# A change to a kernel

A Trainium2 kernel in Tile for eight cores. Each change is traced through the code before it is run; then its result is given, and at the end why.

## The inputs

From the reference program:

~~~python
D_MODEL = 1024
BATCH = 1
SEQ = 512
DEPTH = 2
DEC_BATCH = 1
DEC_SEQ = 256
PAST_LEN = 128
GRID_W = 64
N_EVEN = (DEPTH + 1) // 2
N_ODD = DEPTH // 2
S5_WIDTH = D_MODEL // 2
S5_GROUP = 16
S5_GROUPS = S5_WIDTH // S5_GROUP
S5_STATE = 64
DT_MIN = 1e-3
DT_MAX = 1e-1
NA_HEAD_DIM = 64
NA_HEADS = (D_MODEL // 2) // NA_HEAD_DIM
NA_WIDTH = NA_HEADS * NA_HEAD_DIM
NA_ROWS_MAX = 8
NA_COLS = 16
EVEN_IN = S5_WIDTH + 3 * NA_WIDTH
EVEN_MIX = S5_WIDTH + NA_WIDTH
GQA_HEAD_DIM = 64
GQA_HEADS = D_MODEL // GQA_HEAD_DIM
GQA_KV_HEADS = GQA_HEADS // 4
GQA_GROUP = GQA_HEADS // GQA_KV_HEADS
WINDOW = 128
BLOCK = 128
ODD_IN = (GQA_HEADS + 2 * GQA_KV_HEADS) * GQA_HEAD_DIM
ODD_MIX = GQA_HEADS * GQA_HEAD_DIM
T5_BUCKETS = 32
T5_MAX_DIST = 128
D_FF = 2816
RMS_EPS = 1e-6
NEG_INF = -1e30
kernel_name = 'hybrid_s5_natten_swa_encoder'
~~~

The reference program's inputs, by name, type and shape, before any split over the cores:

~~~text
x_prompt: bfloat16 [1, 512, 1024]
x_sample: bfloat16 [1, 256, 1024]
norm_ffn: bfloat16 [2, 2, 1024]
w_ffn_gate: bfloat16 [2, 2, 1024, 2816]
w_ffn_up: bfloat16 [2, 2, 1024, 2816]
w_ffn_down: bfloat16 [2, 2, 2816, 1024]
norm_mix: bfloat16 [2, 1024]
w_in_even: bfloat16 [1, 1024, 2048]
s5_lam_re: bfloat16 [1, 2, 32, 64]
s5_lam_im: bfloat16 [1, 2, 32, 64]
s5_log_dt: bfloat16 [1, 2, 32]
s5_b_re: bfloat16 [1, 2, 32, 64, 16]
s5_b_im: bfloat16 [1, 2, 32, 64, 16]
s5_c_re: bfloat16 [1, 2, 32, 16, 64]
s5_c_im: bfloat16 [1, 2, 32, 16, 64]
s5_d: bfloat16 [1, 512]
s5_w_glu: bfloat16 [1, 512, 512]
s5_b_glu: bfloat16 [1, 512]
na_rpb: bfloat16 [1, 8, 15, 31]
w_out_even: bfloat16 [1, 1024, 1024]
w_in_odd: bfloat16 [1, 1024, 1536]
gqa_sink: bfloat16 [1, 16]
w_out_odd: bfloat16 [1, 1024, 1024]
t5_table: bfloat16 [32, 16]
norm_final: bfloat16 [1024]
~~~

## The kernel

This version passes the check below. Parts that the changes do not touch are left out, as marked.

~~~python
import numpy as np
from concourse import mybir
import concourse.bass as bass
BF = mybir.dt.bfloat16
F16 = mybir.dt.float16
F32 = mybir.dt.float32
F32R = mybir.dt.float32r
I32 = mybir.dt.int32
AF = mybir.ActivationFunctionType
OP = mybir.AluOpType
AX = mybir.AxisListType
G8 = [list(range(8))]
D = 1024
FF = 2816
TOK = {"P": 64, "S": 32}
MAGIC = 12582912.0
ZW = 96
# ... lines 18 to 25 stand in the diff
        "s5_b_re": (None, None, a, None, None),
        "s5_b_im": (None, None, a, None, None),
        "s5_c_re": (None, None, a, None, None),
        "s5_c_im": (None, None, a, None, None),
        "s5_d": (None, a),
        "na_rpb": (None, a, None, None),
        "gqa_sink": (None, a),
        "t5_table": (None, a),
# ... lines 34 to 44 left out
def _consts():
# ... lines 46 to 50 left out
    for g in range(4):
        for ch in range(16):
            sel[g * 16 + ch, g, 112 + ch] = 1.0
    c["sel"] = sel
    sel2 = np.zeros((128, 8, 176), np.float16)
    for i in range(8):
        for ch in range(16):
            sel2[i * 16 + ch, i, 48 + ch] = 1.0
    c["sel2"] = sel2
    mp = np.full((128, 4, 32), -1e30, np.float32)
    for ct, ws in enumerate((0, 8, 24, 32)):
        for p in range(128):
            q = ct * 16 + p % 16
            st = min(max(q - 8, 0), 48)
            for j in range(32):
                if st <= ws + j < st + 16:
                    mp[p, ct, j] = 0.0
# ... lines 68 to 83 left out
    pw = np.zeros((128, 8, 9), np.float32)
    for q in range(9):
        pw[:, 0:4, q] = q
        pw[:, 4:8, q] = 8 - q
    bi = np.zeros((128, 64), np.float32)
    bi[:] = np.arange(64)
    sg = np.ones((128, 1), np.float32)
    sg[64:] = -1.0
    c["misc"] = np.concatenate([pw.reshape(128, 72), bi, sg], axis=1)
    c["mask"] = np.concatenate([mp.reshape(128, 128), ms.reshape(128, 96)], axis=1).astype(bf)
    return c
def kernel(tc, ins, outs):
    nc = tc.nc
    V, A, PE, SP = nc.vector, nc.scalar, nc.tensor, nc.sync
    consts = {k: nc.inline_tensor(v, name="cst_" + k) for k, v in _consts().items()}
    def mm(out, w, r, start, stop):
        PE.matmul(out, lhsT=w, rhs=r, start=start, stop=stop, skip_group_check=True)
    def bc(ap, shape):
        while ap.ndim < len(shape):
            ap = ap.unsqueeze(ap.ndim)
        return ap.to_broadcast(shape)
    import contextlib
    with contextlib.ExitStack() as es:
        cp = es.enter_context(tc.sbuf_pool(name="cp", bufs=1))
        wp = es.enter_context(tc.sbuf_pool(name="wp", bufs=1))
        ap_ = es.enter_context(tc.sbuf_pool(name="act", bufs=1))
        tp = es.enter_context(tc.sbuf_pool(name="tmp", bufs=2))
        pp = es.enter_context(tc.psum_pool(name="pp", bufs=1))
        ET = mybir.EngineType
        ALL = {ET.PE, ET.Activation, ET.DVE, ET.Pool, ET.SP}
        IO = {ET.Pool, ET.SP}
        cur = [None]
        def region(engines):
            if cur[0] is not None:
                cur[0].__exit__(None, None, None)
            cur[0] = None
            if engines:
                cur[0] = tc.manual_schedule(engines=engines)
                cur[0].__enter__()
# ... lines 123 to 148 stand in the diff
        def load_gu(idx):
            wg = wp.tile([128, 8, 384], BF, name="wg%d%d" % idx, tag="wg", bufs=1)
            wu = wp.tile([128, 8, 384], BF, name="wu%d%d" % idx, tag="wu", bufs=1)
            SP.dma_start(out=wg[:], in_=wslice("w_ffn_gate", idx))
            SP.dma_start(out=wu[:], in_=wslice("w_ffn_up", idx))
            return wg, wu
        gd_ = nc.dram_tensor("gated", [64], BF, kind="Internal")
        gcnt = [0]
        def gate(t):
            g = gcnt[0] % 64
# ... lines 159 to 175 stand in the diff
        ztp = su.tile([128, 8, 208], BF, name="ztp")
        zts = su.tile([128, 4, 192], BF, name="zts")
        V.memset(ztp[:], 0.0)
        V.memset(zts[:], 0.0)
        ldt = su.tile([128, 8], BF, name="ldt")
        PL.dma_start(out=ldt[:], in_=ins["s5_log_dt"][0].rearrange("d g -> (d g)").partition_broadcast(128))
        for k, key in enumerate(("s5_lam_re", "s5_lam_im")):
            PL.dma_start(out=rows[60 + 8 * k:68 + 8 * k, :].rearrange("g (h p) -> g h p", h=2), in_=ins[key][0].rearrange("d g p -> (d g) p").unsqueeze(1).to_broadcast([8, 2, 64]))
        PL.dma_start(out=rows[56:60, :].rearrange("g (j c) -> g j c", j=8), in_=ins["s5_d"][0, :].rearrange("(g c) -> g c", g=4).unsqueeze(1).to_broadcast([4, 8, 16]))
        misc = cp.tile([128, 137], F32, name="misc")
        PL.dma_start(out=misc[:], in_=consts["misc"][:, :])
# ... lines 187 to 200 stand in the diff
        mks = mk[:, 128:224].rearrange("p (a b) -> p a b", a=2)
        onehb = cp.tile([33, 512], BF, name="onehb")
        t5 = cp.tile([32, 2], BF, name="t5")
        bG = cp.tile([128, 2, 386], BF, name="bG")
        zpd = nc.dram_tensor("zpd", [128, 8 * 208], BF, kind="Internal")
        zsd = nc.dram_tensor("zsd", [128, 4 * 192], BF, kind="Internal")
        def mid_loads():
            SP.dma_start(out=bl[0:64, 0], in_=ins["s5_b_re"][0].rearrange("d g p c -> p (d g) c"))
            SP.dma_start(out=bl[64:128, 0], in_=ins["s5_b_im"][0].rearrange("d g p c -> p (d g) c"))
            SP.dma_start(out=bl[0:64, 1], in_=ins["s5_b_im"][0].rearrange("d g p c -> p (d g) c"))
            SP.dma_start(out=bl[64:128, 1], in_=ins["s5_b_re"][0].rearrange("d g p c -> p (d g) c"))
            SP.dma_start(out=crow[:, 0, :], in_=ins["s5_c_re"][0].rearrange("d g c p -> (d g c) p"))
            SP.dma_start(out=crow[:, 1, :], in_=ins["s5_c_im"][0].rearrange("d g c p -> (d g c) p"))
            SP.dma_start(out=onehb[:], in_=consts["oneh"][:, :])
            SP.dma_start(out=t5[:], in_=ins["t5_table"][:, :])
            SP.dma_start(out=mk[:], in_=consts["mask"][:, :])
            for t, c0 in enumerate((512, 1024, 0, 1536)):
                SP.dma_start(out=wie[:, :, t * 64:(t + 1) * 64], in_=ins["w_in_even"][0, :, bass.ds(pid * 64 + c0, 64)].rearrange("(k p) f -> p k f", p=128))
        def late_loads():
            for r in range(4):
                PL.dma_start(out=zts[32 * r:32 * r + 32, :, 128 - 32 * r:159 - 32 * r], in_=ins["na_rpb"][0, 0, 7 - r:11 - r, :].partition_broadcast(32))
            for c in (0, 385):
                PL.dma_start(out=bG[:, :, c], in_=ins["gqa_sink"][0, :].partition_broadcast(128), allow_slow_non_contiguous=True)
            PL.dma_start(out=sel[:], in_=consts["sel"][:, :, :])
# ... lines 225 to 249 stand in the diff
                inc = cc.remote_dma_broadcast_einops(out, inp, remote_sem=recv, **kw)
                cc.wait_inc(recv, inc, acquire=[out])
        def norm_a(s, ci, name, dt=F32):
            T = TOK[s]
            x = X[s]
            sq = tp.tile([128, 8, T], BF, name="sq" + name, tag="sq" + s, bufs=1)
            A.activation(sq[:], x[:], AF.Square)
            xg = tp.tile([128, 8, T], dt, name="xg" + name, tag="xg" + s, bufs=1)
            V.tensor_tensor(xg[:], x[:], bc(cols[:, ci * 8:ci * 8 + 8], [128, 8, T]), OP.mult)
            return sq, xg
        def norm_b(s, sx, dt, name):
            T = TOK[s]
            sq, xg = sx
            ss = psB("ss" + name, (128, T))
            for k in range(8):
                mm(ss[:], ones[:], sq[:, k, :], k == 0, k == 7)
            y = rsq(ss, [128, T], s, name)
            hn = tp.tile([128, 8, T], dt, name="hn" + name, tag="hn" + s, bufs=1)
            for h in range(2):
                V.tensor_tensor(hn[:, 4 * h:4 * h + 4], xg[:, 4 * h:4 * h + 4], y[:].unsqueeze(1).to_broadcast([128, 4, T]), OP.mult)
            return hn
        def rsq(ss, shape, s, name):
            ms = tp.tile(shape, F32, name="ms" + name, tag="ms" + s, bufs=1)
            y = tp.tile(shape, F32, name="y" + name, tag="y" + s, bufs=1)
            a = tp.tile(shape, F32, name="a" + name, tag="a" + s, bufs=1)
            V.tensor_scalar(ms[:], ss[:], 1.0 / D, 1e-6, OP.mult, OP.add)
            V.tensor_scalar(y[:].bitcast(I32), ms[:].bitcast(I32), -0.5, float(0x5f3759df), OP.mult, OP.add)
            for _ in range(2):
                V.scalar_tensor_tensor(a[:], y[:], -0.5, y[:], OP.mult, OP.mult)
                V.tensor_tensor(a[:], a[:], ms[:], OP.mult)
                V.scalar_tensor_tensor(y[:], a[:], 1.5, y[:], OP.add, OP.mult)
            return y
        def norm_ag(s, sx, dt, name):
            T = TOK[s]
            hn = norm_b(s, sx, dt, name)
            out = []
            for h in range(2):
                e_ = ap_.tile([128, 8, 4 * T], dt, name="ev%s%d" % (name, h), tag="ev%s%d" % (s, h), bufs=1)
                collective(s, e_[:], hn[:, 4 * h:4 * h + 4].rearrange("p k t -> p (k t)"), st=(0 if s == "P" else 1) + 2 * h, repeat="R p f -> S p R f")
                out.append(e_[:].rearrange("p r (k t) -> p r k t", k=4))
            return [out[k // 4][:, :, k % 4, :] for k in range(8)]
        def gu_tile(s, ev, wg, wu, send, t, nm):
            T = TOK[s]
            N = 8 * T
            if True:
                g = psA("g" + nm + str(t), (128, N))
                u = psA("u" + nm + str(t), (128, N))
                for ps, w in ((g, wg), (u, wu)):
                    for k in range(8):
                        mm(ps[:], w[:, k, :], ev[k], k == 0, k == 7)
                th = tp.tile([128, N], F32, name="th" + nm + str(t), tag="th" + s)
                A.activation(th[:], g[:], AF.Tanh, scale=0.5)
                V.scalar_tensor_tensor(th[:], th[:], 1.0, g[:], OP.add, OP.mult)
                V.scalar_tensor_tensor(send[:, :, t, :], th[:].rearrange("p (r t) -> p r t", r=8), 0.125, u[:].rearrange("p (r t) -> p r t", r=8), OP.mult, OP.mult)
        def gu_new(s, nm):
            return ap_.tile([128, 8, 3, TOK[s]], F16, name="send" + nm, tag="snd" + s, bufs=1)
        def gu_x(s, send, nm):
            T = TOK[s]
            hr = ap_.tile([128, 8, 3 * T], F16, name="hr" + nm, tag="hr" + s, bufs=1)
            collective(s, hr[:], send[:].rearrange("p r t f -> p r (t f)"), rearrange="R p S f -> S p R f")
            return hr[:].rearrange("p r (t f) -> p r t f", t=3)
        def gate_up(s, ev, wg, wu, nm):
            flush()
            send = gu_new(s, nm)
            for t in range(3):
                gu_tile(s, ev, wg[:, :, t * 128:(t + 1) * 128], wu[:, :, t * 128:(t + 1) * 128], send, t, nm)
            return gu_x(s, send, nm)
        def down_mm(s, acc, hr, wd, k0, k1):
            for kk in range(k0, k1):
                r, t = (kk // 3, kk % 3) if kk < 21 else (7, 2)
                for m in range(8):
                    mm(acc[:, m, :], wd[kk // 2][:, kk % 2, m * 128:(m + 1) * 128], hr[:, r, t, :], kk == 0 and m == 0, kk == 21)
        def wout_mm(s, acc, mix, w, r0, r1):
            for r in range(r0, r1):
                for m in range(8):
                    mm(acc[:, m, :], w[r // 4][:, r % 4, m * 128:(m + 1) * 128], mix[:, r, :], r == 0 and m == 0, r == 7)
        def finish(mmf, n, src, w, scale, ci, dt, nm, mid=None):
            acc = {s: psacc("acc" + nm + s, (128, 8, TOK[s])) for s in "SP"}
            sx = {}
            def upd(s):
                V.scalar_tensor_tensor(X[s][:], acc[s][:], scale, X[s][:], OP.mult, OP.add)
                sx[s] = norm_a(s, ci, nm + s, F32 if dt is not None else BF)
            mmf("S", acc["S"], src["S"], w, 0, n)
            upd("S")
            mmf("P", acc["P"], src["P"], w, 0, n // 2)
            if dt is not None:
                ev["S"] = norm_ag("S", sx["S"], dt, nm + "S")
            else:
                mid("S", sx["S"])
            mmf("P", acc["P"], src["P"], w, n // 2, n)
            upd("P")
            def rest():
                ev["P"] = norm_ag("P", sx["P"], dt, nm + "P")
            if dt is not None:
                pend.append(rest)
            else:
                mid("P", sx["P"])
        pend = []
# ... lines 348 to 367 stand in the diff
            keep = {"bpad", "dg", "trig", "decP", "decS", "PT1", "PT2", "Q1", "Q2", "M0"}
            def small(name, shape=(128, 8), dt=F32):
                return (cp if name in keep else su).tile(list(shape), dt, name=name)
            dtt = small("dtt")
            A.activation(dtt[:], ldt[:], AF.Exp)
            lr, li = small("lr"), small("li")
            V.tensor_tensor(lr[:], lre, dtt[:], OP.mult)
            V.tensor_tensor(li[:], lim, dtt[:], OP.mult)
            f = small("f")
            V.tensor_scalar(f[:], li[:], 1.0 / (2 * np.pi), 0.0, OP.mult, OP.add)
            NPH = 72 + 72 + 8 + 512 + 512
# ... lines 379 to 398 stand in the diff
            SINT = trig[:, 152:664].rearrange("p (a b) -> p a b", a=8)
            COST = trig[:, 664:1176].rearrange("p (a b) -> p a b", a=8)
            yield
            mag = small("mag", (128, 8, 9))
            V.tensor_tensor(mag[:], bc(lr[:], [128, 8, 9]), pw, OP.mult)
            A.activation(mag[:], mag[:], AF.Exp)
            tnh = small("tnh")
            A.activation(tnh[:], lr[:], AF.Tanh, scale=0.5)
            ar, ai = small("ar", (128, 8, 9)), small("ai", (128, 8, 9))
            V.tensor_tensor(ar[:], mag[:], cosq.rearrange("p (a b) -> p a b", a=8), OP.mult)
            V.tensor_tensor(ai[:], mag[:], sinq.rearrange("p (a b) -> p a b", a=8), OP.mult)
            decP = small("decP", (128, 8, 64))
            decS = small("decS", (128, 8, 32))
            DEC = {"P": decP, "S": decS}
# ... lines 413 to 420 stand in the diff
                V.tensor_copy(a1i[:, h:h + 4], ai[:, h:h + 4, q])
                V.tensor_copy(cs1[:, h:h + 4], cosq.rearrange("p (a b) -> p a b", a=8)[:, h:h + 4, q])
            e1, e2, nr = small("e1"), small("e2"), small("nr")
            V.tensor_scalar(e1[:], tnh[:], -1.0, 1.0, OP.mult, OP.add)
            V.reciprocal(e1[:], e1[:])
            V.scalar_tensor_tensor(e1[:], tnh[:], 2.0, e1[:], OP.mult, OP.mult)
            V.tensor_tensor(nr[:], e1[:], cs1[:], OP.mult)
            V.scalar_tensor_tensor(e2[:], sinh_, -2.0, sinh_, OP.mult, OP.mult)
            V.tensor_tensor(nr[:], nr[:], e2[:], OP.add)
            den, crr, cii, tt1 = small("den"), small("crr"), small("cii"), small("tt1")
            V.tensor_tensor(den[:], lre, lre, OP.mult)
            V.tensor_tensor(tt1[:], lim, lim, OP.mult)
            V.tensor_tensor(den[:], den[:], tt1[:], OP.add)
# ... lines 434 to 436 left out
            V.tensor_tensor(crr[:], crr[:], tt1[:], OP.add)
# ... lines 438 to 440 left out
            V.tensor_tensor(cii[:], cii[:], tt1[:], OP.subtract)
            V.scalar_tensor_tensor(cii[:], cii[:], 256.0, den[:], OP.mult, OP.mult)
            yield
            B1, B2 = bl[:, 0], small("B2", (128, 8, 16))
            V.tensor_scalar(B2[:], bl[:, 1], sgn, -1.0, OP.mult, OP.mult)
            bb1, bb2, tb = small("bb1", (128, 8, 16)), small("bb2", (128, 8, 16)), small("tb", (128, 8, 16))
            cb, cib = bc(crr[:], [128, 8, 16]), bc(cii[:], [128, 8, 16])
            V.tensor_tensor(bb1[:], B1, cb, OP.mult)
            V.tensor_tensor(tb[:], B2[:], cib, OP.mult)
            V.tensor_tensor(bb1[:], bb1[:], tb[:], OP.add)
            V.tensor_tensor(bb2[:], B2[:], cb, OP.mult)
            V.tensor_tensor(tb[:], B1, cib, OP.mult)
# ... lines 453 to 471 stand in the diff
            pw_ = psB("ptw", (128, 8, 128), F16)
            for gd in range(8):
                PE.transpose(pw_[:, gd, :], Wp[:, gd].rearrange("p a b -> p (a b)"), identh[:])
            A.copy(PT1[:], pw_[:])
            V.tensor_copy(PT2[:, :, 0:64], pw_[:, :, 64:128])
            V.tensor_scalar(PT2[:, :, 64:128], pw_[:, :, 0:64], -1.0, 0.0, OP.mult, OP.add)
            yield
            crow2 = small("crow2", (128, 128), BF)
            V.tensor_copy(crow2[:, 0:64], crow[:, 1, :])
            V.tensor_copy(crow2[:, 64:128], crow[:, 0, :])
            ptc = psB("ptc", (128, 2, 128), BF)
            PE.transpose(ptc[:, 0, :], crow[:].rearrange("p a b -> p (a b)"), identb[:])
            PE.transpose(ptc[:, 1, :], crow2[:], identb[:])
            C1 = small("C1", (128, 8, 16))
            C2 = small("C2", (128, 8, 16))
            V.tensor_scalar(C1[:].rearrange("p a b -> p (a b)"), ptc[:, 0, :], sgn, 1.0, OP.mult, OP.mult)
            V.tensor_scalar(C2[:].rearrange("p a b -> p (a b)"), ptc[:, 1, :], -1.0, 0.0, OP.mult, OP.add)
            Q1 = small("Q1", (128, 8, 9, 16), F16)
            Q2 = small("Q2", (128, 8, 9, 16), F16)
            for h in (0, 4):
                sh = [128, 4, 9, 16]
# ... lines 493 to 500 stand in the diff
                QE.tensor_tensor(qa[:], c2v, arv, OP.mult)
                QE.tensor_tensor(qb[:], c1v, aiv, OP.mult)
                QE.tensor_tensor(Q2[:, h:h + 4], qa[:], qb[:], OP.subtract)
            yield
            M0 = small("M0", (128, 4, 128), F16)
            dg = small("dg", (128, 4, 128))
            for g in range(4):
                PL.tensor_scalar(dg[:, g], identb[:], dcol[:, g:g + 1], 1.0, OP.mult, OP.mult)
            def build_m0():
                m0p = psB("m0p", (128, 4, 128))
                for g in range(4):
                    for j in range(8):
                        mm(m0p[:, g, 16 * j:128], bpad[:, g, 112 - 16 * j:240 - 16 * j], Q1[:, g, 0:8 - j].rearrange("p a b -> p (a b)"), j == 0, False)
                    for j in range(8):
                        mm(m0p[:, g, 0:16 * (j + 1)], bpad[:, 4 + g, 112 - 16 * j:240 - 16 * j], Q1[:, 4 + g, 8 - j:9].rearrange("p a b -> p (a b)"), False, j == 7)
                V.scalar_tensor_tensor(M0[:], m0p[:], 1.0 / 256, dg[:], OP.mult, OP.add)
            C5["build_m0"] = build_m0
# ... lines 518 to 524 stand in the diff
            C5.update(SINT=SINT, COST=COST, DEC=DEC, PT1=PT1, PT2=PT2, Q1=Q1, Q2=Q2, M0=M0, bP=bP, bS=bS)
        gen = s5_setup()
# ... lines 527 to 554 stand in the diff
        for _ in gen:
            pass
        finish(down_mm, 22, hr, wd, 2.0, 4, F32R, "m0")
        flush()
        region({ET.PE, ET.Pool, ET.SP})
        SINT, COST, DEC, PT1, PT2, Q1, Q2, M0, bP, bS = (C5[k] for k in ("SINT", "COST", "DEC", "PT1", "PT2", "Q1", "Q2", "M0", "bP", "bS"))
        su_cm.__exit__(None, None, None)
        mp_cm = tc.sbuf_pool(name="mp", bufs=1)
        mp = mp_cm.__enter__()
        bgh = C5["bgh"]
        def even_proj(s, ev):
            T = TOK[s]
            N = 8 * T
            p0 = psA("ep0" + s, (128, N))
            p1 = psA("ep1" + s, (128, N))
            for h in range(2):
                for ps, c in ((p1, 128), (p0, 0)):
                    for k in range(4 * h, 4 * h + 4):
                        mm(ps[:], wie32[:, k, c:c + 128], ev[k], k == 0, k == 7)
# ... lines 574 to 580 left out
            A.mul(q[:].rearrange("p (t r c) -> p t r c", t=nt, r=nr_), p0[0:64, :].rearrange("p (r t c) -> p t r c", t=nt, r=nr_), 0.125)
            V.tensor_copy(k_[:], p0[64:128, :])
            A.copy(v[:], p1[64:128, :])
            return q, k_, u, v
        S5 = {s: {} for s in "PS"}
        def s5_sel(s, u):
            T = TOK[s]
            U = S5[s]["U"] = mp.tile([128, 2, 4, T], F16, name="U" + s)
            up = psA("Up" + s, (128, 4, T))
            for g in range(4):
                for j in range(8):
                    mm(up[:, g, :], sel[:, g, 112 - 16 * j:240 - 16 * j], u[:, j, :], g == 0 and j == 0, j == 7)
            A.copy(U[:, 0], up[:])
            V.tensor_copy(U[:, 1], up[:, :, ::-1])
        def s5_v(s):
            T = TOK[s]
            U = S5[s]["U"]
            v1 = psA("V1" + s, (128, 8, T))
            v2 = psA("V2" + s, (128, 8, T))
# ... lines 600 to 662 left out
        def na_score(s, p):
            nt, kw, wss, bias = NAP[s]
            q, k_, _, _ = pr[s]
# ... lines 666 to 681 left out
        def na_vt(s):
            nt, kw, wss, bias = NAP[s]
            _, _, _, v = pr[s]
# ... lines 685 to 738 left out
        SP.dma_start(out=wglu[:], in_=ins["s5_w_glu"][0].rearrange("(r p) f -> p r f", p=128))
        woe = [wp.tile([128, 4, D], BF, name="woe%d" % h, tag="big", bufs=2) for h in range(2)]
# ... lines 741 to 743 left out
        wd = load_d((0, 1), ev["P"])
# ... lines 745 to 768 left out
        woo = [wp.tile([128, 4, D], BF, name="woo%d" % h, tag="big", bufs=2) for h in range(2)]
        def load_odd():
            gate(ev["P"][7][0:1, 0, 0:1])
            for t, src in enumerate((pid * 128, 1024 + (pid // 2) * 64, 1280 + (pid // 2) * 64)):
                w = 128 if t == 0 else 64
                o = (0, 128, 192)[t]
                SP.dma_start(out=wio[:, :, o:o + w], in_=ins["w_in_odd"][0, :, bass.ds(src, w)].rearrange("(k p) f -> p k f", p=128))
        pend.append(load_odd)
        def gqa_bias():
            t5b = ap_.tile([33, 2, 128], BF, name="t5b")
            V.memset(t5b[:], 1.0)
            V.tensor_copy(t5b[0:32], bc(t5[:], [32, 2, 128]))
            tvd = nc.dram_tensor("tvd", [2, 128, 512], BF, kind="Internal")
            for h in range(2):
                tv = psB("tv%d" % h, (128, 512))
                mm(tv[:], t5b[:, h], onehb[:], True, True)
                tvs = ap_.tile([128, 512], BF, name="tvs%d" % h, tag="tvs")
                A.copy(tvs[:], tv[:])
                nc.gpsimd.dma_start(out=tvd[h], in_=tvs[:])
                nc.gpsimd.dma_start(out=bG[:, h, 1:385], in_=bass.AP(tvd, h * 65536 + 128, [[511, 128], [1, 384]]))
        def ffn(idx, gu, wd, ci, nxt, final_out=None, lw=True, mid=None):
            nm = "%d%d" % idx
            gun = None
            for s in "SP":
                hr[s] = gate_up(s, ev[s], gu[0], gu[1], nm + s)
                if s == "S" and mid is not None:
                    mid()
            if nxt is not None:
                gun = load_gu(nxt)
            finish(down_mm, 22, hr, wd, 2.0, ci, F16 if nxt is not None else None, "d" + nm, final_out)
            wdn = []
            if nxt is not None and lw:
                pend.append(lambda: wdn.extend(load_d(nxt, ev["P"])))
            return gun, wdn
        wd10, wd11 = [], []
        pend.append(lambda: load_d((1, 0), ev["P"], wb, wd10, 0, 8))
        gu10, _ = ffn((0, 1), gu01, wd, 2, (1, 0), lw=False, mid=gqa_bias)
        pend.append(lambda: load_d((1, 0), ev["P"], wb, wd10, 8, 11))
        pend.append(lambda: load_d((1, 1), ev["P"], None, wd11, 0, 5))
        gu11, _ = ffn((1, 0), gu10, wd10, 5, (1, 1), lw=False)
        wb_cm.__exit__(None, None, None)
        mp_cm = tc.sbuf_pool(name="mp2", bufs=1)
        mp = mp_cm.__enter__()
        wd = wd11
        def load_woo():
            gate(ev["P"][7][0:1, 0, 0:1])
            for rr in range(2):
# ... lines 816 to 823 stand in the diff
            T = TOK[s]
            N = 8 * T
            p0 = psA("op0" + s, (128, N))
            p1 = psA("op1" + s, (128, N))
            for h in range(2):
                for ps, c in ((p1, 128), (p0, 0)):
                    for k in range(4 * h, 4 * h + 4):
                        mm(ps[:], wio[:, k, c:c + 128], ev[k], k == 0, k == 7)
# ... lines 832 to 835 left out
            A.copy(k_[64:128, :], p1[0:64, :])
            A.mul(q[:], p0[:], 0.125)
            V.tensor_copy(v[:], p1[64:128, :])
            return q, k_, v
        def odd_vt(s):
            nb = TOK[s] // 16
            v = pr[s][2]
            vt = psB("ovt" + s, (128, nb, 64), F16)
            vts = VT[s] = mp.tile([128, nb, 64], F16, name="ovts" + s)
            for b in range(nb):
                PE.transpose(vt[:, b, :], v[:, b * 128:(b + 1) * 128], identh[0:64, 0:64])
            A.copy(vts[:], vt[:])
        GQ = {}
        VT = {}
        osd = {s: mp.tile([128, 8, TOK[s]], F16, name="osd" + s) for s in "SP"}
        def geo(s, n):
            nb = TOK[s] // 16
            b0, b1 = max(0, n - 1), min(nb, n + 2)
            c0 = 129 if n == 0 else 0
            c1 = 257 if n == nb - 1 else (386 if n == 0 else 385)
            return nb, b0, b1, c0, c1, 1 + (b0 - n + 1) * 128, (b1 - b0) * 128
        def g_score(s, n, h):
            nb, b0, b1, c0, c1, kc0, nk = geo(s, n)
            q, k_, _ = pr[s]
            nm = "g%s%d%d" % (s, n, h)
            hs = slice(64 * h, 64 * h + 64)
            sc = psA("sc" + nm, (128, 386))
            mm(sc[:, c0:c1], identb[:], bG[:, h, c0:c1], True, False)
            mm(sc[:, kc0:kc0 + nk], q[hs, n * 128:(n + 1) * 128], k_[hs, b0 * 128:b1 * 128], False, True)
            mx = mp.tile([128, 1], F32, name="mx" + nm, tag="mx", bufs=3)
            V.tensor_reduce(mx[:], sc[:, c0:c1], AX.X, OP.max, negate=True)
            pe = GQ[s, n, h] = mp.tile([128, 386], F16, name="pe" + nm, tag="pe", bufs=4)
# ... lines 868 to 871 left out
        def g_rest(s, n):
            nb, b0, b1, c0, c1, kc0, nk = geo(s, n)
# ... lines 874 to 926 left out
        def final_out(s, sx):
            i, T = "PS".index(s), TOK[s]
            sq, xg = sx
            pt = psB("fo" + s, (T, 8, 128), BF)
            for k in range(8):
                PE.transpose(pt[:, k, :], xg[:, k, :], identb[:])
            ss = psB("ssf" + s, (T, 1))
# ... lines 934 to 947 left out
~~~

## The check

Each version is built for the chip and then run in the instruction-level simulator with its race detector on. The run must end, and the outputs must be finite and agree with the reference within bounds. A version can fail by a data race, a semaphore race, a deadlock, NaN or inf, wrong values, a read of memory that it has not written, or a refusal by the build. The simulator fills memory that was never written with NaN and refuses most reads of bytes that still belong to an earlier tile. Tile gives a tile its slot at its first write; tiles of one tag take their slots in the order in which the code first writes them, while other ready work may be reordered; a deadlock over slots is found when the kernel is built.

## Change 1, to the kernel above

~~~diff
--- before.py
+++ after.py
@@ -18,8 +18,6 @@
 def input_shard_spec():
     a = ("core_a", "core_b", "hbm")
     return {
-        "x_prompt": (None, a, None),
-        "x_sample": (None, a, None),
         "s5_lam_re": (None, None, a, None),
         "s5_lam_im": (None, None, a, None),
         "s5_log_dt": (None, None, a),
@@ -123,26 +121,23 @@
         region(ALL)
         su_cm = tc.sbuf_pool(name="su", bufs=1)
         su = su_cm.__enter__()
-        def dump(name, t):
-            pass
         def psA(name, shape=(128, 512), dt=F32):
             return pp.tile(list(shape), dt, name=name, tag="A", bufs=4)
         def psacc(name, shape, dt=F32):
             return pp.tile(list(shape), dt, name=name, tag="acc", bufs=2)
         def psB(name, shape, dt=F32):
             return pp.tile(list(shape), dt, name=name, tag="B", bufs=2)
+        xa = {}
+        xa["S"] = [su.tile([128, 2, D], BF, name="xaS", tag="xaS")]
+        SP.dma_start(out=xa["S"][0][:], in_=ins["x_sample"][0].rearrange("(b p) d -> p b d", p=128))
         pid = SP.partition_id()
-        xr = {}
-        for s, key in (("P", "x_prompt"), ("S", "x_sample")):
-            xr[s] = su.tile([TOK[s], D], BF, name="xr" + s)
-            SP.dma_start(out=xr[s][:], in_=ins[key][0, :, :])
         identb = cp.tile([128, 128], BF, name="identb")
         A.dma_start(out=identb[:], in_=consts["ident"][:, :])
         rows = su.tile([80, 128], BF, name="rows")
         A.dma_start(out=rows[0:32, :], in_=ins["norm_ffn"][:, :, :].rearrange("a b (k p) -> (a b k) p", p=128))
-        SP.dma_start(out=rows[32:48, :], in_=ins["norm_mix"][:, :].rearrange("a (k p) -> (a k) p", p=128))
+        A.dma_start(out=rows[32:48, :], in_=ins["norm_mix"][:, :].rearrange("a (k p) -> (a k) p", p=128))
+        A.dma_start(out=rows[48:56, :], in_=ins["norm_final"][:].rearrange("(k p) -> k p", p=128))
         A.dma_start(out=rows[76:80, :], in_=ins["s5_b_glu"][0].rearrange("(k p) -> k p", p=128))
-        SP.dma_start(out=rows[48:56, :], in_=ins["norm_final"][:].rearrange("(k p) -> k p", p=128))
         def wslice(key, idx):
             off = (pid * 384 - (pid // 7) * 256).with_bounds(min_val=0, max_val=2432)
             return ins[key][idx[0], idx[1], :, bass.ds(off, 384)].rearrange("(k p) f -> p k f", p=128)
@@ -159,17 +154,26 @@
             gcnt[0] += 1
             v = t.bitcast(BF) if t.dtype != BF else t
             SP.dma_start(out=gd_[g:g + 1].unsqueeze(0), in_=v[0:1, 0:1])
-        def load_d(idx, first, pool=None, ch=None, lo=0, hi=11):
+        def load_d(idx, first, pool=None, ch=None, lo=0, hi=11, lag=2):
             ch = [] if ch is None else ch
-            gate(first[7][0:1, 0, 0:1])
+            if first is not None:
+                gate(first[7][0:1, 0, 0:1])
             for c in range(lo, hi):
-                if c >= lo + 2:
-                    gate(ch[c - 2][0:1, 0, 0:1])
+                if c >= lo + lag:
+                    gate(ch[c - lag][0:1, 0, 0:1])
                 t = (pool or wp).tile([128, 2, D], BF, name="wd%d%d_%d" % (idx[0], idx[1], c), tag="wd", bufs=11)
                 SP.dma_start(out=t[:], in_=ins["w_ffn_down"][idx[0], idx[1], c * 256:(c + 1) * 256, :].rearrange("(k p) f -> p k f", p=128))
                 ch.append(t)
             return ch
         gu00 = load_gu((0, 0))
+        xa["P"] = []
+        for h in range(2):
+            xa["P"].append(su.tile([128, 2, D], BF, name="xaP%d" % h, tag="xaP%d" % h))
+            SP.dma_start(out=xa["P"][h][:], in_=ins["x_prompt"][0, 256 * h:256 * h + 256, :].rearrange("(b p) d -> p b d", p=128))
+        xr = su.tile([96, D], BF, name="xr")
+        for o, (s, key) in ((0, ("P", "x_prompt")), (64, ("S", "x_sample"))):
+            T = TOK[s]
+            SP.dma_start(out=xr[o:o + T, :], in_=ins[key][0, bass.ds(pid * T, T), :])
         PL = nc.gpsimd
         ones = cp.tile([128, 128], BF, name="ones")
         V.memset(ones[:], 1.0)
@@ -187,14 +191,14 @@
         pw = misc[:, 0:72].rearrange("p (a b) -> p a b", a=8)
         bidx = misc[:, 72:136]
         sgn = misc[:, 136:137]
-        for r in range(8):
+        def ztp_loads():
+          for r in range(8):
             PL.dma_start(out=ztp[16 * r:16 * r + 16, :, 144 - 16 * r:175 - 16 * r], in_=ins["na_rpb"][0, 0, 7 - r:15 - r, :].partition_broadcast(16))
         crow = su.tile([128, 2, 64], BF, name="crow")
         bl = su.tile([128, 2, 8, 16], BF, name="bl")
         sel = cp.tile([64, 4, 240], F16, name="sel")
         sel2 = cp.tile([128, 8, 176], F16, name="sel2")
         wie = wp.tile([128, 8, 256], BF, name="wie", tag="wi")
-        bpz = su.tile([128, 4, 8, 32], BF, name="bpz")
         bsz = su.tile([128, 2, 4, 48], BF, name="bsz")
         mk = su.tile([128, 224], BF, name="mk")
         mkp = mk[:, 0:128].rearrange("p (a b) -> p a b", a=4)
@@ -225,25 +229,21 @@
             PL.dma_start(out=sel2[:], in_=consts["sel2"][:, :, :])
             PL.dma_start(out=zpd[:, :], in_=ztp[:].rearrange("p a b -> p (a b)"))
             PL.dma_start(out=zsd[:, :], in_=zts[:].rearrange("p a b -> p (a b)"))
+        def later_loads():
+            bpz = C5["bpz"] = su.tile([128, 4, 8, 32], BF, name="bpz", tag="rbc")
             for ct, ws in enumerate((0, 8, 24, 32)):
                 PL.dma_start(out=bpz[:, ct], in_=bass.AP(zpd, 159 + ws - 16 * ct, [[8 * 208 - 1, 128], [208, 8], [1, 32]]))
             for qt, ws in enumerate((0, 16)):
                 PL.dma_start(out=bsz[:, qt], in_=bass.AP(zsd, 143 + ws - 32 * qt, [[4 * 192 - 1, 128], [192, 4], [1, 48]]))
         identh = cp.tile([128, 128], F16, name="identh")
         X = {}
-        def xstart(s):
-            T = TOK[s]
-            X[s] = ap_.tile([128, 8, T], F32, name="X" + s)
-            pt = psB("xt" + s, (128, 8, T), BF)
+        def xstart():
+            pt = psB("xt", (128, 8, 96), BF)
             for k in range(8):
-                PE.transpose(pt[:, k, :], xr[s][:, k * 128:(k + 1) * 128], identb[0:T, 0:T])
-            V.tensor_copy(X[s][:], pt[:])
-        xstart("S")
-        cols = cp.tile([128, 56], F32, name="cols")
-        pt = psA("rowsT", (128, 56), BF)
-        PE.transpose(pt[:], rows[0:56, :], identb[0:56, 0:56])
-        V.tensor_copy(cols[:], pt[:])
-        xstart("P")
+                PE.transpose(pt[:, k, :], xr[:, k * 128:(k + 1) * 128], identb[0:96, 0:96])
+            for o, s in ((0, "P"), (64, "S")):
+                X[s] = ap_.tile([128, 8, TOK[s]], F32, name="X" + s)
+                V.tensor_copy(X[s][:], pt[:, :, o:o + TOK[s]])
         def collective(s, out, inp, st=None, **kw):
             with tc.collective(replica_groups=G8, shared_outs=[out], sems=1, stream=st if st is not None else (0 if s == "P" else 1)) as cc:
                 (recv,) = cc.sems
@@ -348,20 +348,56 @@
         def flush():
             while pend:
                 pend.pop(0)()
-        ev = {}
         V.tensor_copy(identh[:], identb[:])
-        sx0 = {s: norm_a(s, 0, "n0" + s) for s in "SP"}
-        for s in "SP":
-            ev[s] = norm_ag(s, sx0[s], F32R, "n0" + s)
-        late_loads()
-        mid_loads()
-        wd = load_d((0, 0), ev["P"])
+        cols = cp.tile([128, 56], F32, name="cols")
+        cols2 = cp.tile([128, 24], F32, name="cols2")
+        pt = psB("rowsT", (128, 80), BF)
+        PE.transpose(pt[:], rows[:, :], identb[0:80, 0:80])
+        V.tensor_copy(cols[:], pt[:, 0:56])
+        V.tensor_copy(cols2[:], pt[:, 56:80])
+        ones32 = su.tile([128, 128], F32R, name="ones32")
+        V.tensor_copy(ones32[:], ones[:])
+        evt = {s: [ap_.tile([128, 4, 8 * TOK[s]], F32R, name="ev0%s%d" % (s, h), tag="ev%s%d" % (s, h), bufs=1) for h in range(2)] for s in "SP"}
+        ev = {s: [evt[s][k // 4][:, k % 4, :] for k in range(8)] for s in "SP"}
+        xts, rbc = {"S": [], "P": []}, {}
+        def x_tr(s, j):
+            nb = TOK[s] // 16
+            nk = 4 if s == "S" else 2
+            t = psacc("xt%s%d" % (s, j), (128, nk, 8 * TOK[s]), BF)
+            for kk in range(nk):
+                k = j * nk + kk
+                for b in range(nb):
+                    PE.transpose(t[:, kk, b * 128:(b + 1) * 128], xa[s][b // 2][:, b % 2, k * 128:(k + 1) * 128], identb[:])
+            xts[s].append(t)
+        def x_rstd(s):
+            nb = TOK[s] // 16
+            ss = su.tile([128, nb], F32, name="ss0" + s)
+            for b in range(nb):
+                if b % 2 == 0:
+                    ja = su.tile([128, D], BF, name="ja%s%d" % (s, b), tag="ja")
+                    A.activation(ja[:], xa[s][b // 2][:, b % 2, :], AF.Square, accum_out=ss[:, b:b + 1])
+                else:
+                    jv = su.tile([128, D], BF, name="jv%s%d" % (s, b), tag="jv")
+                    V.scalar_tensor_tensor(jv[:], xa[s][b // 2][:, b % 2, :], 1.0, xa[s][b // 2][:, b % 2, :], OP.mult, OP.mult, accum_out=ss[:, b:b + 1])
+            y = rsq(ss, [128, nb], s, "0" + s)
+            dgr = su.tile([128, nb, 128], F32R, name="dgr" + s, tag="dgr")
+            for b in range(nb):
+                V.tensor_scalar(dgr[:, b], identb[:], y[:, b:b + 1], 1.0, OP.mult, OP.mult)
+            return dgr
+        def x_bc(s, dgr):
+            nb = TOK[s] // 16
+            rb = psB("rb" + s, (128, 8 * TOK[s]))
+            for b in range(nb):
+                mm(rb[:, b * 128:(b + 1) * 128], ones32[:], dgr[:, b], b == 0, True)
+            rbc[s] = su.tile([128, 8 * TOK[s]], F32, name="rbc" + s, tag="rbc")
+            A.copy(rbc[s][:], rb[:])
+        def x_ev(s, j):
+            nk = 4 if s == "S" else 2
+            for kk in range(nk):
+                k = j * nk + kk
+                V.scalar_tensor_tensor(ev[s][k], xts[s][j][:, kk, :], cols[:, k:k + 1], rbc[s][:], OP.mult, OP.mult)
         C5 = {}
         def s5_setup():
-            cols2 = cp.tile([128, 24], F32, name="cols2")
-            pt = psB("rowsT2", (128, 80), BF)
-            PE.transpose(pt[:], rows[:, :], identb[0:80, 0:80])
-            V.tensor_copy(cols2[:], pt[:, 56:80])
             bgh = C5["bgh"] = cp.tile([128, 4], F32, name="bgh")
             V.tensor_scalar(bgh[:], cols2[:, 20:24], 0.5, 0.0, OP.mult, OP.add)
             dcol, lre, lim = cols2[:, 0:4], cols2[:, 4:12], cols2[:, 12:20]
@@ -379,20 +415,20 @@
             phrd = su.tile([128, 2, NPH], F32, name="phrd", tag="su")
             ph, rd = phrd[:, 0], phrd[:, 1]
             def frac(o, n):
-                V.tensor_scalar(rd[:, o:o + n], ph[:, o:o + n], MAGIC, -MAGIC, OP.add, OP.add)
-                V.tensor_tensor(ph[:, o:o + n], ph[:, o:o + n], rd[:, o:o + n], OP.subtract)
+                PL.tensor_scalar(rd[:, o:o + n], ph[:, o:o + n], MAGIC, -MAGIC, OP.add, OP.add)
+                PL.tensor_tensor(ph[:, o:o + n], ph[:, o:o + n], rd[:, o:o + n], OP.subtract)
             fb = bc(f[:], [128, 8, 9])
-            V.tensor_tensor(ph[:, 0:72].rearrange("p (a b) -> p a b", a=8), fb, pw, OP.mult)
-            V.tensor_scalar(ph[:, 72:144], ph[:, 0:72], 0.25, 0.0, OP.add, OP.add)
-            V.tensor_scalar(ph[:, 144:152], f[:], 0.5, 0.0, OP.mult, OP.add)
+            PL.tensor_tensor(ph[:, 0:72].rearrange("p (a b) -> p a b", a=8), fb, pw, OP.mult)
+            PL.tensor_scalar(ph[:, 72:144], ph[:, 0:72], 0.25, 0.0, OP.add, OP.add)
+            PL.tensor_scalar(ph[:, 144:152], f[:], 0.5, 0.0, OP.mult, OP.add)
             frac(0, 152)
+            ph8 = small("ph8")
+            PL.tensor_copy(ph8[:, 0:4], ph[:, 0:72].rearrange("p (a b) -> p a b", a=8)[:, 0:4, 8])
+            PL.tensor_copy(ph8[:, 4:8], ph[:, 0:72].rearrange("p (a b) -> p a b", a=8)[:, 4:8, 0])
+            PL.tensor_tensor(ph[:, 152:664].rearrange("p (a b) -> p a b", a=8), bc(ph8[:], [128, 8, 64]), bidx.unsqueeze(1).to_broadcast([128, 8, 64]), OP.mult)
+            PL.tensor_scalar(ph[:, 664:1176], ph[:, 152:664], 0.25, 0.0, OP.add, OP.add)
+            frac(152, 1024)
             yield
-            ph8 = small("ph8")
-            V.tensor_copy(ph8[:, 0:4], ph[:, 0:72].rearrange("p (a b) -> p a b", a=8)[:, 0:4, 8])
-            V.tensor_copy(ph8[:, 4:8], ph[:, 0:72].rearrange("p (a b) -> p a b", a=8)[:, 4:8, 0])
-            V.tensor_tensor(ph[:, 152:664].rearrange("p (a b) -> p a b", a=8), bc(ph8[:], [128, 8, 64]), bidx.unsqueeze(1).to_broadcast([128, 8, 64]), OP.mult)
-            V.tensor_scalar(ph[:, 664:1176], ph[:, 152:664], 0.25, 0.0, OP.add, OP.add)
-            frac(152, 1024)
             trig = small("trig", (128, NPH))
             A.activation(trig[:], ph, AF.Sin, scale=6.283185)
             sinq, cosq, sinh_ = trig[:, 0:72], trig[:, 72:144], trig[:, 144:152]
@@ -413,8 +449,8 @@
             for s in "PS":
                 n = 8 * TOK[s] // 8
                 for h, q in ((0, 8), (4, 0)):
-                    V.tensor_copy(DEC[s][:, h:h + 4, :], bc(mag[:, h:h + 4, q], [128, 4, n]))
-                V.memset(DEC[s][:, :, 0:1], 0.0)
+                    PL.tensor_copy(DEC[s][:, h:h + 4, :], bc(mag[:, h:h + 4, q], [128, 4, n]))
+                PL.memset(DEC[s][:, :, 0:1], 0.0)
             yield
             a1i, cs1 = small("a1i"), small("cs1")
             for h, q in ((0, 1), (4, 7)):
@@ -453,19 +489,19 @@
             V.tensor_tensor(bb2[:], bb2[:], tb[:], OP.subtract)
             yield
             bpad = small("bpad", (128, 8, 240), F16)
-            V.memset(bpad[:], 0.0)
-            V.tensor_copy(bpad[:, :, 112:128], bb1[:])
-            Wp = small("Wp", (128, 8, 8, 16), F16)
-            twa = su.tile([128, 4, 8, 16], F32, name="twa", tag="qa0")
-            twb = su.tile([128, 4, 8, 16], F32, name="twb", tag="qb0")
+            PL.memset(bpad[:], 0.0)
+            PL.tensor_copy(bpad[:, :, 112:128], bb1[:])
+            Wp = su.tile([128, 8, 8, 16], F16, name="Wp", tag="jv")
+            twa = su.tile([128, 4, 8, 16], F32, name="twa", tag="xaP0")
+            twb = su.tile([128, 4, 8, 16], F32, name="twb", tag="xaP1")
             for h in (0, 4):
                 if h == 0:
                     arv, aiv = ar[:, 0:4, 7::-1], ai[:, 0:4, 7::-1]
                 else:
                     arv, aiv = ar[:, 4:8, 8:0:-1], ai[:, 4:8, 8:0:-1]
-                V.tensor_tensor(twa[:], bb1[:, h:h + 4].unsqueeze(2).to_broadcast([128, 4, 8, 16]), bc(arv, [128, 4, 8, 16]), OP.mult)
-                V.tensor_tensor(twb[:], bb2[:, h:h + 4].unsqueeze(2).to_broadcast([128, 4, 8, 16]), bc(aiv, [128, 4, 8, 16]), OP.mult)
-                V.tensor_tensor(Wp[:, h:h + 4], twa[:], twb[:], OP.add)
+                PL.tensor_tensor(twa[:], bb1[:, h:h + 4].unsqueeze(2).to_broadcast([128, 4, 8, 16]), bc(arv, [128, 4, 8, 16]), OP.mult)
+                PL.tensor_tensor(twb[:], bb2[:, h:h + 4].unsqueeze(2).to_broadcast([128, 4, 8, 16]), bc(aiv, [128, 4, 8, 16]), OP.mult)
+                PL.tensor_tensor(Wp[:, h:h + 4], twa[:], twb[:], OP.add)
             yield
             PT1 = small("PT1", (128, 8, 128), F16)
             PT2 = small("PT2", (128, 8, 128), F16)
@@ -493,8 +529,8 @@
                 QE = V if h == 0 else PL
                 arv, aiv = bc(ar[:, h:h + 4], sh), bc(ai[:, h:h + 4], sh)
                 c1v, c2v = C1[:, h:h + 4].unsqueeze(2).to_broadcast(sh), C2[:, h:h + 4].unsqueeze(2).to_broadcast(sh)
-                qa = su.tile(sh, F32, name="qa%d" % h, tag="qa%d" % h)
-                qb = su.tile(sh, F32, name="qb%d" % h, tag="qb%d" % h)
+                qa = su.tile(sh, F32, name="qa%d" % h, tag="xaP0" if h == 0 else "xaS")
+                qb = su.tile(sh, F32, name="qb%d" % h, tag="xaP1" if h == 0 else "ja")
                 QE.tensor_tensor(qa[:], c1v, arv, OP.mult)
                 QE.tensor_tensor(qb[:], c2v, aiv, OP.mult)
                 QE.tensor_tensor(Q1[:, h:h + 4], qa[:], qb[:], OP.add)
@@ -518,7 +554,7 @@
             yield
             bP = cp.tile([128, 4, 8, 32], BF, name="bP")
             for ct in range(4):
-                PL.tensor_tensor(bP[:, ct], bpz[:, ct], mkp[:, ct].unsqueeze(1).to_broadcast([128, 8, 32]), OP.add)
+                PL.tensor_tensor(bP[:, ct], C5["bpz"][:, ct], mkp[:, ct].unsqueeze(1).to_broadcast([128, 8, 32]), OP.add)
             bS = cp.tile([128, 2, 4, 48], BF, name="bS")
             for qt in range(2):
                 PL.tensor_tensor(bS[:, qt], bsz[:, qt], mks[:, qt].unsqueeze(1).to_broadcast([128, 4, 48]), OP.add)
@@ -527,28 +563,58 @@
         hr, snd = {}, {s: gu_new(s, "00" + s) for s in "PS"}
         w32 = {}
         def conv(t):
-            w32[t] = wp.tile([128, 2, 8, 128], F32R, name="gu32_%d" % t, tag="big", bufs=2)
+            if t < 2:
+                w = wp.tile([128, 2, 8, 128], F32R, name="gu32_%d" % t, tag="big", bufs=2)
+                w32[t] = w[:, 0], w[:, 1]
             for i in range(2):
                 for k in range(0, 8, 4):
-                    (V.tensor_copy if i == 0 else A.copy)(w32[t][:, i, k:k + 4], gu00[i][:, k:k + 4, t * 128:(t + 1) * 128])
+                    A.copy(w32[t][i][:, k:k + 4], gu00[i][:, k:k + 4, t * 128:(t + 1) * 128])
+        def conv2a():
+            w32[2] = [wp.tile([128, 8, 128], F32R, name="gu32_2%d" % i, tag="wd", bufs=11) for i in range(2)]
+        def gut(s, t):
+            gu_tile(s, ev[s], w32[t][0], w32[t][1], snd[s], t, "00" + s)
+        x_tr("S", 0)
+        x_tr("S", 1)
+        dgS = x_rstd("S")
+        x_bc("S", dgS)
         conv(0)
+        x_ev("S", 0)
+        x_ev("S", 1)
+        next(gen, None)
+        ztp_loads()
+        late_loads()
+        mid_loads()
         conv(1)
-        for _ in range(3):
-            next(gen, None)
-        def gut(s, t):
-            gu_tile(s, ev[s], w32[t][:, 0], w32[t][:, 1], snd[s], t, "00" + s)
+        wd = load_d((0, 0), None, None, None, 0, 9, 4)
         gut("S", 0)
+        dgP = x_rstd("P")
+        x_tr("P", 0)
+        x_tr("P", 1)
+        next(gen, None)
+        conv2a()
+        conv(2)
         gut("S", 1)
+        x_bc("P", dgP)
+        x_ev("P", 0)
+        x_ev("P", 1)
+        gut("S", 2)
+        x_tr("P", 2)
+        x_tr("P", 3)
+        x_ev("P", 2)
+        x_ev("P", 3)
         next(gen, None)
+        next(gen, None)
+        next(gen, None)
+        hr["S"] = gu_x("S", snd["S"], "00S")
         gut("P", 0)
-        conv(2)
+        xstart()
+        gut("P", 1)
         next(gen, None)
-        gut("P", 1)
-        gut("S", 2)
-        hr["S"] = gu_x("S", snd["S"], "00S")
+        later_loads()
+        gut("P", 2)
         next(gen, None)
-        gut("P", 2)
         hr["P"] = gu_x("P", snd["P"], "00P")
+        load_d((0, 0), None, None, wd, 9, 11)
         wie32 = wp.tile([128, 8, 256], F32R, name="wie32", tag="big", bufs=2)
         for c in range(2):
             (V.tensor_copy if c == 0 else A.copy)(wie32[:, :, 128 * c:128 * c + 128], wie[:, :, 128 * c:128 * c + 128])
@@ -816,8 +882,6 @@
                 SP.dma_start(out=woo[rr][:], in_=ins["w_out_odd"][0, 512 * rr:512 * rr + 512, :].rearrange("(r p) f -> p r f", p=128))
             load_d((1, 1), ev["P"], None, wd11, 5, 11)
         pend.append(load_woo)
-        for s in "PS":
-            dump("x4" + s, X[s][:])
         flush()
         region({ET.PE, ET.Pool, ET.SP})
         def odd_proj(s, ev):
~~~

### Trace

1. The hunks, in order.
   - Shard spec: `x_prompt` and `x_sample` leave it, so every core gets the full arrays.
   - Loads: `xa["S"]`, `xa["P"]` and `xr` [96, D] in `su`; two `rows` loads move to the Activation queue.
   - `load_d`: optional `first`, and a `lag`.
   - `ztp_loads` and `later_loads`: functions now; `bpz` takes tag `rbc`.
   - `xstart`: one 96-row transpose in PSUM tag B.
   - First norm: `norm_ag` with its gathers gives way to `x_tr`, `x_rstd`, `x_bc`, `x_ev` (tags acc, B, `ja`, `jv`, `dgr`, `rbc`, `evS0` to `evP1`).
   - `s5_setup`: phases, `DEC`, `bpad`, `Wp` move to Pool; `twa`, `twb`, `qa`, `qb`, `Wp` take old tags.
   - Main sequence: reordered; `w32[2]` uses tag `wd`.
   - `dump`: removed.

2. Loads. `x_sample` has 256 rows, so `(b p) d` with p=128 gives b=2 and matches [128, 2, D]. `x_prompt` gives two halves of 256 rows. `xr[o:o+T]` fills 0:64 from `pid*64` and 64:96 from `pid*32`, on SP, where `pid` is made. Does rank order match? `w_in_even` at `pid*64` feeds S5 groups sharded by the same axes, so shard index and `pid` agree. All 80 partitions of `rows` are written: 0:32, 32:48, 48:56, 56:60, 60:68, 68:76, 76:80, all traced before `rowsT`.

3. Token layout. The old gather ordered columns (r, t), that is token r*T+t. `x_tr` puts block b, partition p in column b*128+p, the same token number. The feature is k*128+partition, and `cols[:, k:k+1]` for k 0..7 is norm 0, as `norm_a(s, 0, ...)` used. `ev[s][k]` is now [128, 8T] instead of [128, 8, T]. Is it sliced in three dimensions? The gate on `first[7][0:1, 0, 0:1]` would be, but the first two `load_d` calls pass None, and `finish` with `flush()` replaces `ev["P"]` before the next one.

4. PSUM. `x_tr` S: 4*256*2 = 2048 bytes; P: 2*512*2 = 2048; one bank each. Tag acc has two slots: S0, S1, then P0, P1 wait for `x_ev("S", 0)` and `("S", 1)`, then P2, P3 wait for `x_ev("P", 0)` and `("P", 1)`. Could PE block on itself? `x_ev` of P0 needs `rbc["P"]`, whose matmul in `x_bc("P", dgP)` stands before `x_tr("P", 2)` on PE. It needs `dgP`, produced by DVE before that. No cycle there. `rowsT` takes 160 bytes per partition, and `xt` 8*96*2 = 1536 bytes.

5. `x_bc` start flags: `b == 0` only. The Trainium skill's PSUM page says a first matmul clears the bits of the whole bank in its quadrants and a later unflagged one overwrites where the bit is clear. Blocks b=0..3 write disjoint columns 0:128 to 384:512, so b=1 and b=3 overwrite stale data. ones.T @ diag(y) gives y of token column on every partition, which is right.

6. `x_rstd`. `ss` columns 0 and 2 come from ACT, 1 and 3 from DVE, with fp32 accumulators; `rsq` reads them all after. `jv` and `ja` hold only bf16 discards. `rsq` divides by D, as in `norm_b`. `dgr` is tagged with one slot: `dgrP` waits for the two `x_bc("S")` matmuls, already issued. `x_ev` has one PSUM input (`xts`) and one SBUF input (`rbc`), so the one-PSUM-input rule holds. `ones32` and `dgr` are both F32R, as is the matmul pair.

7. Tag `wd`, 11 slots. `load_d(..., 0, 9, 4)` takes 9; gates read `ch[c-4]` for c=4..8, tiles 0..4, already loaded. `w32[2]` takes two: 8*128*4 = 4096 bytes, equal to 2*1024*2. Then wd 9 and 10 are the twelfth and thirteenth. Do they wait for tiles 0 and 1, which only `finish` releases, while `finish` needs 9 and 10? Tile allocates slots from a free pool; the two `w32[2]` tiles are free after `gut("P", 2)`, issued on PE before and not waiting for SP's later loads. The cycle does not form. With lo=9 and lag 2, no gate fires for c=9 or 10, and `wd` ends at 11 entries.

8. Tag `big`, two slots: `w32[0]`, `w32[1]`, then `wie32` after `gut("P", 0)` has released the first. `w32[t]` is a pair of [128, 8, 128] views for t<2 and two tiles for t=2; `w32[t][i][:, k:k+4]` works for both. `conv(2)` precedes `gut("S", 2)` in code.

9. Generator steps. Call 1 does phases; call 2 `trig`; calls 3, 4, 5 `mag`/`DEC`, `cii`, `bb2`; call 6 `bpad`/`Wp`; call 7 `PT1`; the closing loop does the rest. `mid_loads` (bl, crow) comes before call 5. `later_loads` comes after call 6 and before the final step that reads `C5["bpz"]`. `bpz` is 2048 bytes in the slot of `rbcP`, last read by `x_ev("P", 3)`, issued earlier on DVE. `zpd` is stored in `late_loads`, after `ztp_loads` fills `ztp`. Lines between the yields are partly left out; an extra yield would move work later without breaking these orders.

10. Reused `su` tags. `xaP0` holds 4096 bytes; `twa` 2048, `qa0` 2304. `xaS` takes `qa4`, `ja` grows to 2304 for `qb4`, `jv` takes `Wp` at 2048. All readers of `xa` (`x_tr`, `x_rstd`) are traced before call 6. The Pool operations have SBUF operands only; `bb1`, `ar`, `mag` and `misc` are SBUF. Pool read-after-write across instructions gets Tile's semaphores.

11. `xstart` writes `X` for both streams before the first `upd`, the first reader now that `sx0` is gone. The transposes start at 192-byte multiples, with even runs, so every bf16 pair fills an aligned word.

12. Space. `su` gains about 23.3 KB (`xa` 12288, `xr` 2048, `ja` 2304, `jv`, `dgr`, `rbc` 2048 each, `ones32` 512) and drops about 17.4 KB (old `xr` pair 4096, `qa`/`qb` 9216, `bpz` and `Wp` 2048 each). The net is near 6 KB; the total cannot be formed from the printed lines.

13. The removed gathers take their waits with them; their consumer now reads locally written `ev` tiles, which Tile orders. The `gu_x` collectives keep their own shared outputs.

14. No fault was found. The riskiest new access is wd 9 and 10 behind `w32[2]` in tag `wd`, closed by the release after `gut("P", 2)`. Residual risk is `su` growth. The forecast is a pass.

Verdict before the run: it passes the check (chance of passing: 77 in 100).

### Result

The version passed the check.

## Why change 1 passed

A near version deadlocked:

~~~text
concourse.bass_interp.DeadlockException: Deadlock detected!
Tile gu32_20_289 (needed by I-387, InstTensorCopy from kernel.py::571) is waiting for a slot of tag 'wd' of pool 'wp' (bufs=11); all of that tag's slots are held by wd00_0_291, wd00_10_318, wd00_1_293, wd00_2_295, wd00_3_297, wd00_4_300, wd00_5_303, wd00_6_306, wd00_7_309, wd00_8_312, wd00_9_315.
If the tiles on a line above must be live at the same time, raise bufs= for their tag or give some of them another tag.
Core 0, ins I-388, InstTensorCopy from kernel.py::571 deadlocked waiting for instruction I-387, InstTensorCopy from kernel.py::571 to start in instruction I-388
[cut]
~~~

From that version to this one:

~~~diff
--- before.py
+++ after.py
@@ -572,6 +572,4 @@
         def conv2a():
             w32[2] = [wp.tile([128, 8, 128], F32R, name="gu32_2%d" % i, tag="wd", bufs=11) for i in range(2)]
-        def conv2b():
-            conv(2)
         def gut(s, t):
             gu_tile(s, ev[s], w32[t][0], w32[t][1], snd[s], t, "00" + s)
@@ -588,6 +586,5 @@
         mid_loads()
         conv(1)
-        conv2a()
-        wd = load_d((0, 0), None, lag=4)
+        wd = load_d((0, 0), None, None, None, 0, 9, 4)
         gut("S", 0)
         dgP = x_rstd("P")
@@ -595,5 +592,6 @@
         x_tr("P", 1)
         next(gen, None)
-        conv2b()
+        conv2a()
+        conv(2)
         gut("S", 1)
         x_bc("P", dgP)
@@ -617,4 +615,5 @@
         next(gen, None)
         hr["P"] = gu_x("P", snd["P"], "00P")
+        load_d((0, 0), None, None, wd, 9, 11)
         wie32 = wp.tile([128, 8, 256], F32R, name="wie32", tag="big", bufs=2)
         for c in range(2):
~~~

Tag `wd` of pool `wp` has eleven slots, and thirteen tiles now pass through it during the first FFN: eleven `wd00` weight tiles and the two `w32[2]` tiles named `gu32_2%d`. Tiles of one tag take slots in the order in which the code first writes them. The `wd00` tiles are held until `finish(down_mm, 22, hr, wd, ...)` reads them. That cannot happen before `gut("S", 2)` and `gut("P", 2)` have read `w32[2]`.

The near version called `load_d((0, 0), None, lag=4)` for all eleven tiles. Its `conv2a()` stood earlier but only calls `wp.tile`, which takes no slot. The first writes came later, in `conv2b()`. The message lists `wd00_0` to `wd00_10` as holders of every slot, with `gu32_20` waiting.

Here `load_d((0, 0), None, None, None, 0, 9, 4)` writes nine tiles, `conv(2)` then writes the two `gu32_2` tiles, and that makes eleven. Only after `gut("P", 2)` and `gu_x("P", ...)` does `load_d((0, 0), None, None, wd, 9, 11)` write the last two. They take the slots that the `gu32_2` tiles release after their last matmuls, and none of those matmuls needs weight tiles 9 and 10. The deciding rule, a slot at first write, is the build's and is stated with the check.

The trace in hindsight. The forecast was right. Step 7 decided it: nine weight tiles, then two `w32[2]` tiles, then weight tiles 9 and 10 behind the release after `gut("P", 2)`. Step 7 falls short in one place: it says gates read "tiles 0..4, already loaded", while with lag 4 those gates are what make SP wait for them; the tiles are right. Step 12 says `su` gains "about 23.3 KB"; its own items, with `ja` at 2304, sum to 23296 bytes, so the figure holds. Step 5 names only "b=1 and b=3" as overwriting stale data; in the P stream b=2 does so in the same way, and its conclusion stands. Step 9 rested on left-out lines between the yields, and step 12 could not form a total; the pass settles both doubts for the build and the simulator. A run on a chip: not run.

To carry over. When a change lends slots of a tag to extra tiles, list the first writes of that tag in code order, not the `tile()` calls, and check that each tile past the slot count waits only on readers that do not need it.
